# A change to a kernel

A Trainium2 kernel in raw Bass. Each change is traced through the code before it is run; then its result is given, and at the end why.

## The inputs

From the reference program:

~~~python
D_MODEL = 1024
BATCH = 1
SEQ = 256
DEPTH = 2
DEC_BATCH = 8
DEC_SEQ = 1
PAST_LEN = 1024
PAGE_SIZE = 128
N_A_LAYERS = DEPTH // 2
N_B_LAYERS = DEPTH - N_A_LAYERS
CHUNK = 128
D_SGU = 2 * D_MODEL
SGU_GROUPS = 8
SGU_GROUP_DIM = D_SGU // SGU_GROUPS
N_HEADS = 16
QK_NOPE_DIM = 128
QK_ROPE_DIM = 64
V_HEAD_DIM = 128
Q_LORA_RANK = 384
KV_LORA_RANK = 256
ROPE_THETA = 10000.0
D_FF = -(-8 * D_MODEL // (3 * 256)) * 256
ATTN_SCALE = (QK_NOPE_DIM + QK_ROPE_DIM) ** -0.5
EPS = 1e-6
Q_BLOCK = 128
kernel_name = "yoco_chunk_sgu_mla_decoder_step"
_drawn_inputs = setup_inputs
def setup_inputs(seed: int = 0) -> dict:
    key = jax.random.key(seed)
    ks = jax.random.split(key, 26)
    f32 = jnp.float32
    def w(k, shape, fan_in):
        return jax.random.normal(k, shape, f32) * fan_in ** -0.5
    def gain(k, shape):
        return 1.0 + 0.05 * jax.random.normal(k, shape, f32)
    n_pages = PAST_LEN // PAGE_SIZE
    n_used = DEC_BATCH * n_pages
    n_phys = n_used + max(1, n_used // 4)
    perm = jax.random.permutation(ks[3], n_phys)[:n_used]
    page_table = perm.reshape(DEC_BATCH, n_pages).astype(jnp.int32)
    return {
        "x_prompt": jax.random.normal(ks[0], (BATCH, SEQ, D_MODEL), f32),
        "x_sample": jax.random.normal(ks[1], (DEC_BATCH, DEC_SEQ, D_MODEL), f32),
        "cache_kv_latent": jax.random.normal(ks[2], (n_phys, PAGE_SIZE, KV_LORA_RANK), f32),
        "cache_k_rope": jax.random.normal(ks[4], (n_phys, PAGE_SIZE, QK_ROPE_DIM), f32),
        "page_table": page_table,
        "norm_mix": gain(ks[5], (DEPTH, D_MODEL)),
        "sgu_w_in": w(ks[6], (N_A_LAYERS, D_MODEL, 2 * D_SGU), D_MODEL),
        "sgu_v_norm": gain(ks[7], (N_A_LAYERS, D_SGU)),
        "sgu_w_s": 0.5 * w(ks[8], (N_A_LAYERS, SGU_GROUPS, CHUNK, CHUNK), CHUNK),
        "sgu_b_s": 1.0 + 0.1 * jax.random.normal(ks[9], (N_A_LAYERS, SGU_GROUPS, CHUNK), f32),
        "sgu_w_out": w(ks[10], (N_A_LAYERS, D_SGU, D_MODEL), D_SGU),
        "norm_ffn": gain(ks[11], (DEPTH, D_MODEL)),
        "ffn_w_in": w(ks[12], (DEPTH, D_MODEL, 2 * D_FF), D_MODEL),
        "ffn_w_out": w(ks[13], (DEPTH, D_FF, D_MODEL), D_FF),
        "kv_norm": gain(ks[14], (D_MODEL,)),
        "w_dkv": w(ks[15], (D_MODEL, KV_LORA_RANK + QK_ROPE_DIM), D_MODEL),
        "kv_latent_norm": gain(ks[16], (KV_LORA_RANK,)),
        "w_uk": w(ks[17], (KV_LORA_RANK, N_HEADS, QK_NOPE_DIM), KV_LORA_RANK),
        "w_uv": w(ks[18], (KV_LORA_RANK, N_HEADS, V_HEAD_DIM), KV_LORA_RANK),
        "w_dq": w(ks[19], (N_B_LAYERS, D_MODEL, Q_LORA_RANK), D_MODEL),
        "q_norm": gain(ks[20], (N_B_LAYERS, Q_LORA_RANK)),
        "w_uq": w(ks[21], (N_B_LAYERS, Q_LORA_RANK, N_HEADS * (QK_NOPE_DIM + QK_ROPE_DIM)), Q_LORA_RANK),
        "w_o": w(ks[22], (N_B_LAYERS, N_HEADS * V_HEAD_DIM, D_MODEL), N_HEADS * V_HEAD_DIM),
        "final_norm": gain(ks[23], (D_MODEL,)),
    }
def setup_inputs(seed=0):
    import zlib
    import numpy as np
    out = dict(_drawn_inputs(seed))
    spreads = {}
    factors = {'q_norm': 8.0}
    for name, (base, spread) in spreads.items():
        noise = np.random.default_rng([zlib.crc32(name.encode()), seed]).standard_normal(out[name].shape)
        drawn = base * np.exp(spread * noise) if base else spread * noise
        out[name] = __import__('jax').numpy.asarray(drawn.astype(out[name].dtype))
    for name, factor in factors.items():
        out[name] = (out[name] * factor).astype(out[name].dtype)
    return out
~~~

## The kernel

This version passes the check below. Parts that the changes do not touch are left out, as marked.

~~~python
from contextlib import ExitStack
import numpy as np
import concourse.bass as bass
from concourse import mybir
F32 = mybir.dt.float32
F32R = mybir.dt.float32r
I32 = mybir.dt.int32
ACT = mybir.ActivationFunctionType
ALU = mybir.AluOpType
AX = mybir.AxisListType.X
P = 128
D = 1024
NP_, NS = 256, 8
T = NP_ + NS
# ... lines 15 to 20 left out
H = 16
PAIRS = H // 2
# ... lines 23 to 44 left out
for _name, _chunks, _slabs in (("v", KS, KS), ("u", KS, KS), ("so", KD, 2 * KD), ("fi0", 0, 2 * KF),
                               ("fo0", KD, FO * KD), ("dq", KQ, KQ), ("kv", 3, 3), ("qa", 0, 3 * PAIRS * KQ // BLK), ("pr", 0, PAIRS),
# ... lines 47 to 57 left out
def wait(eng, sem, c, i=0, k=0):
    if isinstance(i, int):
        if c + k * i > 0:
            eng.wait_ge(sem, c + k * i)
    else:
        eng.wait_ge(sem, i * k + c if k else c)
def build(nc, xT, w_stream, w_uv, gains, v_gain, lat_gain, q_gain, wsT, ws00_in, bs, cosT, sinT, w_ukT, pages, table,
          y_out, c_out, kr_out, v_out):
    with ExitStack() as ctx:
        def sb(name, shape, dt=F32, c=ctx):
            return c.enter_context(nc.sbuf_tensor(name, shape, dt))
        def sem(name):
            return ctx.enter_context(nc.semaphore(name))
        ps = ctx.enter_context(nc.psum_tensor("ps", [P, 8, 512], F32))
# ... lines 72 to 93 left out
        off_diag = sb("off_diag", [NS, NS, H])
        on_diag = sb("on_diag", [NS, NS, H])
        strips = sb("strips", [P, H])
# ... lines 97 to 109 left out
            ws00 = sb("ws00", [P, GROUPS, 1], c=a)
            vs = sb("vs", [P, KS, NS], c=a)
            mbs = sb("mbs", [P, KS, NS], c=a)
            yv = sb("yv", [P, NS + 2], c=a)
            Rv = sb("Rv", [P, NS + 2], c=a)
            vthi = sb("vthi", [P, KS, 2, P], F32R, a)
            vtlo = sb("vtlo", [P, KS, 2, P], F32R, a)
            u = sb("u", [P, 4, T], c=a)
            ghi = sb("ghi", [P, KS, T], F32R, a)
            glo = sb("glo", [P, KS, T], F32R, a)
        with ExitStack() as f:
            ahi = sb("ahi", [P, KF, T], F32R, f)
            alo = sb("alo", [P, KF, T], F32R, f)
            f_end = sb("f_end", [P, 1], c=f)
        with ExitStack() as g:
            x2_gap = sb("x2_gap", [P, X2_AT], c=g)
            x2hi = sb("x2hi", [P, KD, T], F32R, g)
# ... lines 127 to 140 stand in the diff
        qns = sb("qns", [P, H, NS])
        swap = work[:, 6, 0:P]
        def parts(x):
            x = x.rearrange("p a b -> p (a b)")
            return (x[:, 0:3 * T].rearrange("p (a b) -> p a b", a=3),
                    x[:, 0:2 * NP_].rearrange("p (a b) -> p a b", a=2),
                    x[:, 3 * T:3 * T + 6 * P].rearrange("p (a b) -> p a b", a=2),
                    x[:, 3 * T + 6 * P:3 * T + 6 * P + 2 * NP_].rearrange("p (a b) -> p a b", a=2))
        cqhi, vhi, pthi, khi = parts(xhi[:])
        cqlo, vlo, ptlo, klo = parts(xlo[:])
        acc = ps[:, 5, 0:T]
        Rq = tt[:, 2, :]
        pr = tt[:].rearrange("p a t -> p (a t)")[:, 0:6 * P].rearrange("p (e k) -> p e k", e=2)
        ps_ = sq[:].rearrange("p a t -> p (a t)")[:, 0:2 * P]
        pT = sq[:].rearrange("p a t -> p (a t)")[:, 2 * P:4 * P].rearrange("p (b k) -> p b k", b=2)
        flat = work[:].rearrange("p a t -> p (a t)")
        os_ = flat[:, 0:NS * LAT].rearrange("p (s c) -> p s c", s=NS)
        qlt = flat[:, 0:4 * LAT].rearrange("p (a c) -> p a c", a=4)
        qrs = flat[:, 7 * T:7 * T + PAIRS * NS].rearrange("p (a s) -> p a s", a=PAIRS)
        last_pages = pg[:, BUFS - 1].rearrange("p g k -> p (g k)")
        ukT = last_pages[:, 0:H * LAT].rearrange("p (h c) -> p h c", h=H)
        uvraw = last_pages[:, 0:H * LAT].rearrange("p (h v) -> p h v", v=P)
# ... lines 163 to 168 left out
        dd, ww = by_strip(room(NS, 5 * H)), by_strip(room(NS, 5 * H))
        lw = room(NS, 4 * H).rearrange("p (j h) -> p j h", j=4)
        l4, ll, rr, wn, mn, nsn = (room(NS, H) for _ in range(6))
        wt = room(NS, P).rearrange("p (j h) -> p j h", j=4)
        wnd = room(NS, NS * H).rearrange("p (s h) -> p s h", s=NS)
        nst = room(NS, NS * H).rearrange("p (s h) -> p s h", s=NS)
        cNs = room(NS, LAT)
        selw = room(P, NS * H).rearrange("p (s h) -> p s h", s=NS)
        ols = room(P, KL * H * NS).rearrange("p (c h s) -> p c h s", c=KL, h=H)
        ov = room(P, 4 * P)
        olt = room(P, 2 * LAT)
        raw_ready = [sem(f"raw_ready{r}") for r in range(RING)]
        raw_first, hi_first, lo_first, xg_done = map(sem, ("raw_first", "hi_first", "lo_first", "xg_done"))
        h_in = [sem(f"h_in{q}") for q in range(KD // 2)]
        gains_in, sgu_in, rope_in, uk_in, uv_in, tab_in = map(
            sem, ("gains_in", "sgu_in", "rope_in", "uk_in", "uv_in", "tab_in"))
        pages_ready = [sem(f"pages_ready{r}") for r in range(BUFS)]
        v_saved, ckr_saved, y_saved = map(sem, ("v_saved", "ckr_saved", "y_saved"))
        const_done, wsm_done = map(sem, ("const_done", "wsm_done"))
        hi_ready, lo_ready, slab_used = map(sem, ("hi_ready", "lo_ready", "slab_used"))
        psum_read = sem("psum_read")
        sq_done, acc_done, sum_done, root_done, norm_step, rms_ready = map(
            sem, ("sq_done", "acc_done", "sum_done", "root_done", "norm_step", "rms_ready"))
        xhi_done, xlo_done = map(sem, ("xhi_done", "xlo_done"))
        gelu_done, wshi_done, wslo_done, vsr_done, vs_done, vt_done, vthi_done, vtlo_done = map(
            sem, ("gelu_done", "wshi_done", "wslo_done", "vsr_done", "vs_done", "vt_done", "vthi_done", "vtlo_done"))
        mix_done, mixr_done, mbs_done, gt_done, ghi_done, glo_done = map(
# ... lines 196 to 203 stand in the diff
        q_done, qnhi_done, qlow_done, rope_cos, rope_sin, rope_swap, qr_done, qrhi_done, qrlo_done = map(
            sem, ("q_done", "qnhi_done", "qlow_done", "rope_cos", "rope_sin", "rope_swap", "qr_done", "qrhi_done", "qrlo_done"))
        qns_done, qrs_done, qsr_done, ql_done, qla_done, qlb_done, qlt_done, qsla_done, qslb_done = map(
            sem, ("qns_done", "qrs_done", "qsr_done", "ql_done", "qla_done", "qlb_done", "qlt_done", "qsla_done",
                  "qslb_done"))
        k_done, khi_done, klo_done, vhi_done, vlo_done = map(
            sem, ("k_done", "khi_done", "klo_done", "vhi_done", "vlo_done"))
        sc_done, max_done, nm_done, exp_done, ri_done, pn_done, pt_done, pthi_done, ptlo_done = map(
            sem, ("sc_done", "max_done", "nm_done", "exp_done", "ri_done", "pn_done", "pt_done", "pthi_done", "ptlo_done"))
        pv_done, ohi_done, olo_done = map(sem, ("pv_done", "ohi_done", "olo_done"))
        ssc_done, snm_done, sexp_done, spt_done, ptc_done, spv_done, os_done = map(
            sem, ("ssc_done", "snm_done", "sexp_done", "spt_done", "ptc_done", "spv_done", "os_done"))
        new_done, nst_done, nsn_done, cns_done, wz_done, mn_done, dd_done, ww_done, sum_step, wt_done = map(
            sem, ("new_done", "nst_done", "nsn_done", "cns_done", "wz_done", "mn_done", "dd_done", "ww_done",
                  "sum_step", "wt_done"))
        wnd_done, wtt_done, selw_done, ol_done, olc_done, olt_done, ols_done, uvs_done, ov_done, ovt_done, ohis_done, olos_done = map(
            sem, ("wnd_done", "wtt_done", "selw_done", "ol_done", "olc_done", "olt_done", "ols_done", "uvs_done", "ov_done", "ovt_done",
                  "ohis_done", "olos_done"))
        y_done, hg_done = map(sem, ("y_done", "hg_done"))
# ... lines 223 to 235 left out
        def kr_ready(e):
            e.wait_ge(kr_done, 1)
        def turned_bank(p):
            return ps[:, 5 if p % 2 else 3, 0:T]
# ... lines 240 to 303 left out
        def _(pool):
# ... lines 305 to 337 left out
            for sign in (1, -1):
                pool.affine_select(out=off_diag[:], in_=off_diag[:], compare_op=ALU.is_ge, fill=NEG, base=0,
                                   pattern=[[-sign, NS], [0, H]], channel_multiplier=sign).then_inc(const_done, 1)
                pool.affine_select(out=on_diag[:], in_=on_diag[:], compare_op=ALU.is_ge, fill=0.0, base=0,
                                   pattern=[[-sign, NS], [0, H]], channel_multiplier=sign).then_inc(const_done, 1)
                pool.wait_ge(const_done, 13 if sign == 1 else 15)
            for j in range(4):
                pool.affine_select(out=strips[:], in_=strips[:], compare_op=ALU.not_equal, fill=1.0, base=-32 * j,
                                   pattern=[[-1, H]], channel_multiplier=1).then_inc(const_done, 1)
                pool.wait_ge(const_done, 16 + j)
            splits(1, AHEAD)
            for z in range(4):
                pool.tensor_copy(swap[:, 32 * z:32 * z + 32], ident[:, 32 * (z ^ 1):32 * (z ^ 1) + 32]).then_inc(swap_done, 1)
# ... lines 351 to 366 left out
        def _(act):
            def split(c, i=0, k=0):
# ... lines 369 to 372 left out
                act.activation(whi[:, c % RING, :], raw[:, c % RING, :], ACT.Copy).then_inc(hi_ready, 1)
# ... lines 374 to 388 left out
            def prepare(name, m, i=0, k=0):
# ... lines 390 to 393 left out
                else:
                    act.wait_ge(sq_done, SQ0[NQ[name]] + m + 1)
                    act.activation(h[:, at, :], h[:, at, :], ACT.Copy, scale=gn[:, G[name], at, :]).then_inc(hg_done, 1)
            def gained(name, at):
                act.activation(xhi[:, at, :], h[:, at, :], ACT.Copy,
                               scale=gn[:, G[name], at, :]).then_inc(xhi_done, 1)
                if name == "mix1":
                    act.activation(x2hi[:, at, :], h[:, at, :], ACT.Copy,
# ... lines 402 to 405 left out
            def first_high(m):
                act.wait_ge(xg_done, m + 1)
                act.activation(xhi[:, m, :], ps[:, XB[m % 3], 0:T], ACT.Copy).then_inc(xhi_done, 1)
            act.wait_ge(raw_first, 16)
            act.activation(whi[:, 0, 0:SLAB // 2], raw[:, 0, 0:SLAB // 2], ACT.Copy).then_inc(hi_first, 1)
# ... lines 411 to 413 left out
            act.activation(whi[:, 0, SLAB // 2:SLAB], raw[:, 0, SLAB // 2:SLAB], ACT.Copy).then_inc(hi_ready, 1)
# ... lines 415 to 426 left out
            def vt_hi(u_, i):
                wait(act, vt_done, u_ + 1, i, 4)
                act.activation(vthi[:, i * 4 + u_].rearrange("p a b -> p (a b)"), ps[:, 6 + u_ % 2, 0:NP_],
                               ACT.Copy).then_inc(vthi_done, 1)
            def v_chunk(u_, i):
# ... lines 432 to 437 left out
                act.activation(vsr[:, i * 4 + u_, :], v[:, u_ % 4, NP_:T], ACT.Copy).then_inc(vsr_done, 1)
# ... lines 439 to 458 left out
            def mixing_high(half):
                for c in range(2):
                    act.activation(wshi[:, c, 4 * half:4 * half + 4], wsraw[:, 4 * half:4 * half + 4], ACT.Copy,
# ... lines 462 to 470 left out
            def u_chunk(u_, i, ahead=True):
# ... lines 472 to 475 left out
                act.activation(ghi[:, i * 4 + u_, :], ps[:, 4 + u_ % 4, 0:T], ACT.Copy).then_inc(ghi_done, 1)
# ... lines 477 to 494 left out
            def ffn_in(layer):
                s0, n0 = STAGES[f"fi{layer}"]
                A0 = KF * layer
                def pair(w, i):
# ... lines 499 to 504 left out
                    act.activation(ahi[:, i * 2 + w, :], ps[:, (n0 + 2 * w + 1) % BANKS, 0:T],
                                   ACT.Copy).then_inc(ahi_done, 1)
# ... lines 507 to 521 left out
            for d in range(KQ):
                split(s0 + d + AHEAD)
                act.wait_ge(cqr_done, d + 1)
                square(NQ["q"], d, ps[:, d, 0:T])
            s0, n0 = STAGES["kv"]
            split(s0 + AHEAD)
            root("q")
            split(s0 + 1 + AHEAD)
            act.wait_ge(lat_done, 1)
            square(NQ["lat"], 0, ps[:, 6, 0:T])
            act.wait_ge(gqs_done, 1)
            for d in range(KQ):
                act.wait_ge(cqs_done, d + 1)
                act.activation(cqhi[:, d, :], ps[:, d, 0:T], ACT.Copy, scale=gq[:, d, :]).then_inc(cqhi_done, 1)
            act.wait_ge(lat_done, 2)
            square(NQ["lat"], 1, ps[:, 7, 0:T])
            split(s0 + 2 + AHEAD)
            def splits_up_to(c, done):
                for x in range(done, c):
                    split(x)
# ... lines 542 to 548 stand in the diff
                    x = 3 * p + 1 + e
                    done = splits_up_to(QA_S + KQ * x // BLK + AHEAD + 1, done)
                    wait_query(act, x)
                    act.activation(qns[:, 2 * p + e, :], ps[:, 1 + e, NP_:T], ACT.Copy).then_inc(qns_done, 1)
                    act.activation(ohi[:, 2 * p + e, :], ps[:, 1 + e, 0:T], ACT.Copy).then_inc(qnhi_done, 1)
                return done
# ... lines 555 to 564 stand in the diff
            for g in range(1, PAIRS // 2):
                turned_queries(2 * g - 2)
                turned_queries(2 * g - 1)
                done = queries(2 * g, done)
                if g == 1:
                    act.wait_ge(c_done, KL)
                    act.activation(cThi[:], ps[:, 6:8, 0:NP_], ACT.Copy).then_inc(cthi_done, 1)
                    act.activation(cT[:], ps[:, 6:8, 0:T], ACT.Copy).then_inc(ct_done, 1)
                done = queries(2 * g + 1, done)
            turned_queries(PAIRS - 2)
            turned_queries(PAIRS - 1)
            def keys_high(p):
                act.wait_ge(k_done, p + 1)
                act.wait_ge(sc_done, 2 * p)
                act.activation(khi, key_views(4), ACT.Copy).then_inc(khi_done, 1)
            def values_high(p):
                act.wait_ge(slab_used, PR_S + p + 1)
                act.wait_ge(pv_done, p)
                act.activation(vhi, key_views(1), ACT.Copy).then_inc(vhi_done, 1)
# ... lines 584 to 588 left out
            def turned_high(p, e):
                act.wait_ge(pt_done, 2 * p + e + 1)
                act.wait_ge(pv_done, p)
                act.activation(pthi[:, e, :], ps[:, 2 + e, 0:3 * P], ACT.Copy).then_inc(pthi_done, 1)
            def heads_high(p):
                act.wait_ge(pv_done, p + 1)
                act.activation(ohi[:, 2 * p:2 * p + 2, 0:NP_], key_views(0), ACT.Copy).then_inc(ohi_done, 1)
# ... lines 596 to 600 left out
            def sample_turned(s):
                act.wait_ge(spt_done, s + 1)
                act.wait_ge(spv_done, s)
                act.activation(pT, key_views(6)[:, :, 0:P], ACT.Copy).then_inc(ptc_done, 1)
            def sample_out(s):
                act.wait_ge(spv_done, s + 1)
                act.activation(os_[:, s, :], ps[:, 7, 0:LAT], ACT.Copy).then_inc(os_done, 1)
            keys_high(0)
            act.wait_ge(ql_done, 1)
            act.activation(qlt[:, 0:2, :], key_views(6), ACT.Copy).then_inc(qla_done, 1)
            for p in range(PAIRS):
                exponentials(p, 0)
                if p == 0:
                    act.wait_ge(qlt_done, 1)
                    act.activation(qsl[:, 0].rearrange("p s (g j) -> p s g j", j=4),
                                   ps[:, 6, :].rearrange("p (g j s) -> p s g j", g=4, j=4)[:, 0:NS],
                                   ACT.Copy).then_inc(qsla_done, 1)
# ... lines 618 to 620 left out
                if p == PAIRS - 1:
                    act.wait_ge(uvs_done, 1)
                    act.activation(ov, ps[:, 6, :], ACT.Copy).then_inc(ov_done, 1)
# ... lines 624 to 626 left out
                if p == JOIN + 1:
                    act.wait_ge(ol_done, 1)
                    act.activation(olt, ps[:, 7, :], ACT.Copy).then_inc(olc_done, 1)
# ... lines 630 to 633 left out
                if p < PAIRS - 1:
                    keys_high(p + 1)
                else:
                    act.wait_ge(ovt_done, 1)
                    act.activation(ohi[:, :, NP_:T], ps[:, 4, :].rearrange("p (h s) -> p h s", h=H)[:, :, 0:NS],
                                   ACT.Copy).then_inc(ohis_done, 1)
# ... lines 640 to 655 left out
        def _(dve):
            def lo_of(out, full, hi):
                return dve.tensor_tensor(out, full, hi.bitcast(F32), ALU.subtract)
            def add_square(q, m, i=0, k=0):
# ... lines 660 to 669 left out
                dve.tensor_tensor(total[:] if last else acc, acc, sq[:, m % 2, :], ALU.add).then_inc(acc_done, 1)
            def inverse_root(name, R):
                refined(NQ[name], ps[:, 4, 0:T], yr[:], R[:])
            def refined(q, square, y, R):
                dve.wait_ge(root_done, q + 1)
                n = NORMS[q][1]
                dve.scalar_tensor_tensor(out=square, in0=square, scalar=n * EPS, in1=y, op0=ALU.add,
# ... lines 677 to 681 left out
                dve.scalar_tensor_tensor(out=R, in0=square, scalar=1.5, in1=y, op0=ALU.add,
# ... lines 683 to 700 left out
            def first_low(m):
                dve.wait_ge(xhi_done, m + 1)
                lo_of(xlo[:, m, :], ps[:, XB[m % 3], 0:T], xhi[:, m, :]).then_inc(xlo_done, 1)
# ... lines 704 to 716 left out
            def vt_lo(u_, i):
                at = i * 4 + u_
                wait(dve, vthi_done, u_ + 1, i, 4)
                lo_of(vtlo[:, at].rearrange("p a b -> p (a b)"), ps[:, 6 + u_ % 2, 0:NP_],
# ... lines 721 to 744 left out
            def mixing_low(half):
                g = slice(4 * half, 4 * half + 4)
# ... lines 747 to 763 left out
            dve.tensor_tensor(by_group(mbs[:]), by_group(mbs[:]), bsb[:, :, 0:1].broadcast_to([P, GROUPS, 2 * NS]),
                              ALU.add).then_inc(mbs_done, 1)
            dve.wait_ge(mbs_done, 2)
            scaled_u(2, 0)
            def gate(u_, i):
# ... lines 769 to 771 left out
                dve.tensor_copy(ps[:, bank, NP_:T], mbs[:, at, :]).then_inc(mbc_done, 1)
                mixed = ps[:, bank, 0:NP_].rearrange("p (a t) -> p a t", a=2)
                dve.scalar_tensor_tensor(out=mixed, in0=mixed, scalar=gv[:, at, :],
                                         in1=bsb[:, i * 2 + u_ // 2, :].unsqueeze(1).broadcast_to([P, 2, P]),
                                         op0=ALU.mult, op1=ALU.add).then_inc(mixr_done, 1)
# ... lines 777 to 780 left out
            def u_chunk(u_, i, ahead=True):
# ... lines 782 to 786 left out
                lo_of(glo[:, at, :], ps[:, 4 + u_ % 4, 0:T], ghi[:, at, :]).then_inc(glo_done, 1)
# ... lines 788 to 796 left out
            def residual(stage, name, per):
                s0, n0 = STAGES[stage]
                def chunk(m, i, k):
                    at = i * k + m if k else m
                    wait(dve, slab_used, s0 + per * (m + 1), i, per * k)
                    dve.tensor_tensor(h[:, at, :], ps[:, (n0 + m) % BANKS, 0:T], h[:, at, :],
                                      ALU.add).then_inc(psum_read, 1)
# ... lines 804 to 806 left out
            def ffn_in(layer):
                s0, n0 = STAGES[f"fi{layer}"]
                A0 = KF * layer
                def pair(w, i):
# ... lines 811 to 815 left out
                    dve.tensor_tensor(up, up, Ra[:], ALU.mult).then_inc(usc_done, 1)
                    wait(dve, usc_done, A0 + w + 1, i, 2)
                    wait(dve, silu_done, A0 + w + 1, i, 2)
                    dve.tensor_tensor(up, up, sq[:, w % 2, :], ALU.mult).then_inc(act_done, 1)
                    wait(dve, ahi_done, A0 + w + 1, i, 2)
                    lo_of(alo[:, i * 2 + w, :], up, ahi[:, i * 2 + w, :]).then_inc(alo_done, 1)
                inverse_root(f"ffn{layer}", Ra)
                if layer == 0:
                    dve.wait_ge(v_saved, 16)
                else:
                    dve.wait_ge(ckr_saved, 32)
                for w in range(2):
                    pair(w, 0)
                with dve.Fori(1, KF // 2) as i:
                    for w in range(2):
                        pair(w, i)
            residual("so", "ffn0", 2)
# ... lines 833 to 842 stand in the diff
            for d in range(KQ):
                dve.wait_ge(slab_used, s0 + d + 1)
                dve.tensor_tensor(ps[:, d, 0:T], ps[:, d, 0:T], Ra[:], ALU.mult).then_inc(cqr_done, 1)
                add_square(NQ["q"], d)
            s0, n0 = STAGES["kv"]
            def latent(e):
                dve.wait_ge(slab_used, s0 + e + 1)
                c = ps[:, 6 + e, 0:T]
                dve.tensor_tensor(c, c, Ra, ALU.mult).then_inc(lat_done, 1)
            latent(0)
            inverse_root("q", Rq)
            def normed(d):
                dve.tensor_tensor(ps[:, d, 0:T], ps[:, d, 0:T], Rq, ALU.mult).then_inc(cqs_done, 1)
            def normed_low(d):
                dve.wait_ge(cqs_done, d + 1)
                dve.wait_ge(cqhi_done, d + 1)
                dve.scalar_tensor_tensor(out=cqlo[:, d, :], in0=ps[:, d, 0:T], scalar=gq[:, d, :],
                                         in1=cqhi[:, d, :].bitcast(F32), op0=ALU.mult,
                                         op1=ALU.subtract).then_inc(cqlo_done, 1)
# ... lines 862 to 865 left out
            normed(2)
            normed_low(1)
            normed_low(2)
            latent(1)
            for e in range(KL):
                add_square(NQ["lat"], e)
            kp = ps[:, 3, 0:T]
            dve.wait_ge(slab_used, s0 + 3)
            dve.tensor_tensor(kp, kp, Ra, ALU.mult).then_inc(krs_done, 1)
            dve.wait_ge(krs_done, 1)
            dve.wait_ge(cqlo_done, KQ)
            dve.tensor_tensor(Ra, kp, sinb, ALU.mult).then_inc(krsin_done, 1)
            dve.tensor_tensor(tt[:, 0, :], kp, cosb, ALU.mult).then_inc(psum_read, KQ + 3)
            def keys_turned():
                dve.wait_ge(krswap_done, 1)
                dve.wait_ge(psum_read, QA_N)
                dve.tensor_tensor(ps[:, 5, 0:T], ps[:, 5, 0:T], tt[:, 0, :], ALU.add).then_inc(krsum_done, 1)
# ... lines 883 to 892 stand in the diff
                    chunk = ps[:, 6 + c, 0:T]
                    dve.scalar_tensor_tensor(out=chunk, in0=chunk, scalar=gl[:, c, :], in1=Rc, op0=ALU.mult,
                                             op1=ALU.mult).then_inc(c_done, 1)
            def latents_low():
                dve.wait_ge(cthi_done, 1)
                dve.wait_ge(ct_done, 1)
                dve.wait_ge(c_done, KL)
                lo_of(cTlo[:], ps[:, 6:8, 0:NP_], cThi[:]).then_inc(ctlo_done, 1)
            def query_rope(p):
                wait_query(dve, 3 * p)
                if p > 1:
                    dve.wait_ge(rope_swap, p - 1)
                    dve.wait_ge(qr_done, p - 1)
                dve.tensor_tensor(tt[:, 1 + p % 2, :], ps[:, 0, 0:T], sinb, ALU.mult).then_inc(rope_sin, 1)
                dve.tensor_tensor(sq[:, p % 2, :], ps[:, 0, 0:T], cosb, ALU.mult).then_inc(rope_cos, 1)
            def query_low(p, e):
                dve.wait_ge(qnhi_done, 2 * p + e + 1)
                lo_of(olo[:, 2 * p + e, :], ps[:, 1 + e, 0:T], ohi[:, 2 * p + e, :]).then_inc(qlow_done, 1)
            def query_turned(p):
                dve.wait_ge(rope_cos, p + 1)
# ... lines 913 to 920 stand in the diff
            keys_turned()
            inverse_root("lat", Rc)
            keys_turned_low()
            query_rope(1)
            query_low(1, 0)
            query_low(1, 1)
            for g in range(1, PAIRS // 2):
                query_turned(2 * g - 2)
                query_turned(2 * g - 1)
                query_rope(2 * g)
                query_turned_low(2 * g - 2)
                query_turned_low(2 * g - 1)
                if g == 1:
                    latents()
                query_low(2 * g, 0)
                query_low(2 * g, 1)
                query_rope(2 * g + 1)
                query_low(2 * g + 1, 0)
                if g == 1:
                    latents_low()
                if g == 2:
                    dve.memset(qsr[ROPE:P, 0], 0.0).then_inc(qsr_done, 1)
                    dve.memset(qsr[0:ROPE, 1], 0.0).then_inc(qsr_done, 1)
                query_low(2 * g + 1, 1)
            for p in (PAIRS - 2, PAIRS - 1):
                query_turned(p)
            for p in (PAIRS - 2, PAIRS - 1):
                query_turned_low(p)
            def keys_low(p):
                dve.wait_ge(khi_done, p + 1)
# ... lines 951 to 962 stand in the diff
                                    qrs[64 * e:64 * e + 64]).then_inc(qsr_done, 1)
            def values_low(p):
                dve.wait_ge(vhi_done, p + 1)
                dve.wait_ge(pv_done, p)
                lo_of(vlo, key_views(1), vhi).then_inc(vlo_done, 1)
            def maximum(p, e):
                dve.wait_ge(sc_done, 2 * p + e + 1)
                if p:
                    dve.wait_ge(pt_done, 2 * p + e - 1)
                for part, (lo, hi_) in enumerate(((0, P), (P, 3 * P))):
                    dve.tensor_tensor_reduce(out=pr[:, e, lo:hi_], in0=ps[:, 2 + e, lo:hi_], in1=mask[:, lo:hi_], scale=1.0,
                                             scalar=NEG, op0=ALU.add, op1=ALU.max,
                                             accum_out=mxh[:, e, part:part + 1]).then_inc(max_done, 1)
                dve.wait_ge(max_done, 2 * (2 * p + e) + 2)
                dve.tensor_scalar(nmh[:, e, :], mxh[:, e, :], -1.0, None, ALU.mult).then_inc(nm_done, 1)
            def normal(p, e):
                dve.wait_ge(exp_done, 2 * (2 * p + e) + 2)
# ... lines 980 to 984 left out
            def turned_low(p, e):
                dve.wait_ge(pthi_done, 2 * p + e + 1)
                dve.wait_ge(pv_done, p)
                lo_of(ptlo[:, e, :], ps[:, 2 + e, 0:3 * P], pthi[:, e, :]).then_inc(ptlo_done, 1)
            def heads_low(p):
                dve.wait_ge(ohi_done, p + 1)
                lo_of(olo[:, 2 * p:2 * p + 2, 0:NP_], key_views(0), ohi[:, 2 * p:2 * p + 2, 0:NP_]).then_inc(olo_done, 1)
# ... lines 992 to 994 left out
            maxima, sums = (ps[0:NS, 5, x * P:(x + 1) * P].rearrange("p (j h) -> p j h", j=4)[:, :, 0:H] for x in (1, 2))
            def differences():
# ... lines 997 to 1000 left out
                dve.tensor_tensor(nst, ps[0:NS, 5, 0:P].rearrange("p (s h) -> p s h", s=NS), off_diag[:],
                                  ALU.add).then_inc(nst_done, 1)
# ... lines 1003 to 1009 left out
                dve.tensor_tensor(dd[:, 0:4, :], mn.unsqueeze(1).broadcast_to([NS, 4, H]), maxima,
                                  ALU.subtract).then_inc(dd_done, 1)
                dve.tensor_tensor(dd[:, 4, :], mn, nsn, ALU.subtract).then_inc(dd_done, 1)
            def weights():
# ... lines 1014 to 1016 left out
                dve.tensor_reduce(l4, lw.rearrange("p j h -> p h j"), AX, ALU.add).then_inc(sum_step, 1)
                dve.wait_ge(sum_step, 2)
                dve.tensor_tensor(ll, l4, ww[:, 4, :], ALU.add).then_inc(sum_step, 1)
# ... lines 1020 to 1023 left out
                dve.tensor_tensor(wt[:, :, 0:H], ww[:, 0:4, :], rr.unsqueeze(1).broadcast_to([NS, 4, H]),
# ... lines 1025 to 1027 left out
                dve.tensor_tensor(wnd, on_diag[:], wn.unsqueeze(1).broadcast_to([NS, NS, H]), ALU.mult).then_inc(wnd_done, 1)
            def spread():
                dve.wait_ge(wtt_done, 1)
                dve.tensor_tensor(selw, strips[:].unsqueeze(1).broadcast_to([P, NS, H]),
                                  ps[:, 5, 3 * P:3 * P + NS].unsqueeze(2).broadcast_to([P, NS, H]),
                                  ALU.mult).then_inc(selw_done, 1)
            for p in range(PAIRS):
# ... lines 1035 to 1051 left out
                if p < PAIRS - 1:
                    keys_low(p + 1)
                else:
                    dve.wait_ge(ohis_done, 1)
                    lo_of(olo[:, :, NP_:T], ps[:, 4, :].rearrange("p (h s) -> p h s", h=H)[:, :, 0:NS],
                          ohi[:, :, NP_:T]).then_inc(olos_done, 1)
                if p == JOIN:
                    differences()
                if p == JOIN + 1:
                    dve.wait_ge(olt_done, 1)
                    dve.tensor_copy(ols, ps[:, 5, :].rearrange("p (c s k) -> p c k s", c=KL, s=NS)[:, :, 0:H]).then_inc(
# ... lines 1063 to 1075 left out
        def _(pe):
            def passes(out, whi_, wlo_, mhi, mlo, start, stop):
                pe.matmul(out, whi_, mhi, start=start, stop=False)
                pe.matmul(out, whi_, mlo, start=False, stop=False)
                return pe.matmul(out, wlo_, mhi, start=False, stop=stop)
            def main(c, n, blocks, rhs, i=0, ks=0, kn=0, ready=None, part=None, bank_free=True, bank=None):
# ... lines 1082 to 1084 left out
                for b in range(*part or (blocks,)):
# ... lines 1086 to 1090 left out
                    w = slice(j * P, j * P + P)
                    last = passes(out, whi[:, s % RING, w], wlo[:, s % RING, w], *rhs(b), b == 0, b == blocks - 1)
# ... lines 1093 to 1110 left out
            for b in range(KD // 2):
                pe.wait_ge(xlo_done, b + 1)
                w = slice(b * P, b * P + P)
# ... lines 1114 to 1119 left out
            for b in range(KD // 2, KD):
                pe.wait_ge(xlo_done, b + 1)
                w = slice(b * P, b * P + P)
                last = passes(ps[:, 0, 0:T], whi[:, 0, w], wlo[:, 0, w], *x_of(b), False, b == KD - 1)
# ... lines 1124 to 1135 left out
            def mix(u_, i):
# ... lines 1137 to 1139 left out
                for c in range(2):
                    last = passes(ps[:, 4 + u_ % 4, c * P:c * P + P], vthi[:, at, c, :], vtlo[:, at, c, :],
# ... lines 1142 to 1149 left out
            pe.matmul(ps[:, 4, 0:NS], ones[:], total[:, NP_:T], start=True, stop=True)
# ... lines 1151 to 1214 left out
            def query_chunk(p, z):
                x = 3 * p + z
                if p == 0:
                    pe.wait_ge(cqlo_done, z + 1)
# ... lines 1219 to 1221 left out
                    pe.wait_ge(qlow_done, 2 * p - 2 + z)
                for b in range(KQ):
                    at = KQ * x + b
                    s, j = QA_S + at // BLK, at % BLK
                    if j == 0:
                        pe.wait_ge(lo_ready, s + 1)
                    if x == 0:
                        pe.wait_ge(cqlo_done, b + 1)
                    w = slice(j * P, j * P + P)
                    last = passes(ps[:, z, 0:T], whi[:, s % RING, w], wlo[:, s % RING, w],
                                  cqhi[:, b, :], cqlo[:, b, :], b == 0, b == KQ - 1)
                    if j == BLK - 1:
                        last.then_inc(slab_used, 1)
                    elif b == KQ - 1:
                        last.then_inc(q_done, 1)
            def query_swap(p):
                pe.wait_ge(rope_sin, p + 1)
# ... lines 1239 to 1248 stand in the diff
                    query_chunk(p, z)
            queries(0)
            pe.wait_ge(cqs_done, KQ)
            norm_sum("lat")
            pe.wait_ge(krsin_done, 1)
            pe.wait_ge(swap_done, 4)
            pe.matmul(ps[:, 5, 0:T], swap, Ra, start=True, stop=True).then_inc(krswap_done, 1)
            queries(1)
            for p in range(2, PAIRS, 2):
                query_swap(p - 2)
                query_swap(p - 1)
                queries(p)
                queries(p + 1)
            query_swap(PAIRS - 2)
            query_swap(PAIRS - 1)
            def keys(p, e):
                s = (PR_S + p) % RING
# ... lines 1266 to 1268 left out
                for c in range(KL):
                    w = slice((KL * e + c) * P, (KL * e + c + 1) * P)
                    last = passes(ps[:, 4, e * NP_:(e + 1) * NP_], whi[:, s, w], wlo[:, s, w], cThi[:, c, :],
# ... lines 1272 to 1274 left out
            def values(p):
                s = (PR_S + p) % RING
                if p:
                    pe.wait_ge(vlo_done, p)
                if p == JOIN + 1:
                    pe.wait_ge(cns_done, 1)
                for kb in range(2):
                    for c in range(KL):
                        w = slice((4 + 2 * c) * P, (6 + 2 * c) * P)
                        k = slice(kb * P, kb * P + P)
                        last = passes(ps[:, 1, kb * NP_:(kb + 1) * NP_], cThi[:, c, k], cTlo[:, c, k], whi[:, s, w],
                                      wlo[:, s, w], c == 0, c == KL - 1)
                last.then_inc(slab_used, 1)
            def scores(p):
                pe.wait_ge(klo_done, p + 1)
                if p:
                    pe.wait_ge(ptlo_done, 2 * p)
                for e in range(2):
                    for lo, width, q0 in ((0, P, 0), (P, 2 * P, P)):
                        out = ps[:, 2 + e, lo:lo + width]
# ... lines 1295 to 1302 stand in the diff
                for b in range(3):
                    last = pe.transpose(ps[:, 2 + e, b * P:b * P + P], pr[:, e, b * P:b * P + P], ident[:])
                last.then_inc(pt_done, 1)
            def attend(p):
                if p:
                    pe.wait_ge(olo_done, p)
                pe.wait_ge(vlo_done, p + 1)
                for e in range(2):
                    pe.wait_ge(ptlo_done, 2 * p + e + 1)
                    w = slice(e * P, e * P + P)
                    passes(ps[:, 0, e * NP_:(e + 1) * NP_], vhi[:, 0, w], vlo[:, 0, w], pthi[:, e, 0:NP_],
                           ptlo[:, e, 0:NP_], True, False)
                    last = passes(ps[:, 0, e * NP_ + P:(e + 1) * NP_], vhi[:, 1, w], vlo[:, 1, w],
                                  pthi[:, e, NP_:3 * P], ptlo[:, e, NP_:3 * P], False, True)
                last.then_inc(pv_done, 1)
            def sample_queries():
                pe.wait_ge(zero_done, 1)
                pe.wait_ge(ct_done, 1)
                pe.wait_ge(ctlo_done, 1)
                pe.wait_ge(qns_done, H)
# ... lines 1323 to 1336 left out
            def sample_scores(s):
# ... lines 1338 to 1345 left out
                def strip(j):
                    return ps[32 * j:32 * j + H, 5, 0:2 * P].rearrange("p (g k) -> p g k", g=2)
# ... lines 1348 to 1363 left out
            def sample_attend(s):
# ... lines 1365 to 1367 left out
                for b in range(2):
                    for j in range(4):
                        last = pe.matmul(ps[32 * j:32 * j + H, 7, 0:LAT], pT[:, b, 32 * j:32 * j + H],
                                         pg[:, s % BUFS, 2 * j + b, KEYT:PAGE], start=b == 0, stop=b == 1)
                last.then_inc(spv_done, 1)
            def totals():
                pe.wait_ge(sexp_done, NS)
                pe.wait_ge(vlo_done, JOIN + 1)
                for c in range(KL):
                    pe.matmul(ps[0:NS, 5, 0:P], cT[:, c, NP_:T], qsl[:, c].rearrange("p s h -> p (s h)"), start=c == 0,
                              stop=False)
                pe.matmul(ps[0:NS, 5, 0:P], kr[:, NP_:T], qsr[:, 0].rearrange("p s h -> p (s h)"), start=False, stop=True)
                pe.transpose(ps[0:NS, 5, P:2 * P], nms[:], ident[:])
                pe.transpose(ps[0:NS, 5, 2 * P:3 * P], rss[:], ident[:])
                for c in range(KL):
                    last = pe.transpose(ps[0:NS, 1, c * P:(c + 1) * P], cT[:, c, NP_:T], ident[:])
# ... lines 1384 to 1388 left out
            def sample_latents():
# ... lines 1390 to 1393 left out
                for a in range(2):
                    for j in range(4):
                        pe.matmul(ps[32 * j:32 * j + H, 7, a * LAT:(a + 1) * LAT], wnd[:, 4 * a + j, :], cNs, start=True,
                                  stop=False)
                    for j in range(4):
                        last = pe.matmul(ps[32 * j:32 * j + H, 7, a * LAT:(a + 1) * LAT], selw[:, 4 * a + j, :],
# ... lines 1400 to 1410 left out
                pe.wait_ge(uv_in, 16)
                pe.wait_ge(ols_done, 1)
                for g in range(4):
                    for c in range(KL):
                        for j in range(4):
                            hd = 4 * g + j
                            last = pe.matmul(ps[32 * j:32 * j + NS, 6, g * P:(g + 1) * P], ols[:, c, hd, :],
                                             uvraw[:, KL * hd + c, :], start=c == 0, stop=c == KL - 1)
                last.then_inc(uvs_done, 1)
            def turn_sample_heads():
                pe.wait_ge(klo_done, PAIRS)
                pe.wait_ge(ov_done, 1)
                for g in range(4):
                    last = pe.transpose(ps[:, 4, g * P:(g + 1) * P], ov[:, g * P:(g + 1) * P], ident[:])
                last.then_inc(ovt_done, 1)
            pe.wait_ge(ctlo_done, 1)
            for e in range(2):
# ... lines 1428 to 1435 stand in the diff
                    turn_sample_queries()
                if p and END[p - 1] is not None:
                    turn_probs(END[p - 1])
                if p == JOIN + 1:
                    turn_weights()
                if p == PAIRS - 1:
                    sample_heads()
                values(p)
                if p and END[p - 1] is not None:
                    sample_attend(END[p - 1])
                if MID[p] is not None:
                    sample_scores(MID[p])
                if p == JOIN + 1:
                    sample_latents()
                for e in range(2):
                    turn(p, e)
                    if p < PAIRS - 1:
                        keys(p + 1, e)
                if p == PAIRS - 1:
# ... lines 1455 to 1482 left out
def kernel(**inputs):
# ... lines 1484 to 1496 left out
    w_uq = x["w_uq"][0].reshape(KQ, P, H, NOPE + ROPE)
    blocks = []
    for p in range(PAIRS):
# ... lines 1500 to 1503 left out
    uk, uv = (x[w].reshape(KL, P, H, P).transpose(2, 0, 1, 3) for w in ("w_uk", "w_uv"))
    for p in range(PAIRS):
# ... lines 1506 to 1515 left out
    pos = np.concatenate([np.arange(NP_, dtype=f32), np.full(NS, PAST, f32)])
# ... lines 1517 to 1519 left out
    arrays = {
        "xT": np.concatenate([x["x_prompt"].reshape(NP_, D), x["x_sample"].reshape(NS, D)]).T,
        "w_stream": w_stream,
        "w_uv": x["w_uv"].reshape(KL, P, H, P).transpose(1, 2, 0, 3).reshape(P, H * KL, P),
# ... lines 1524 to 1550 left out
    return (y[:NP_][None], y[NP_:][:, None], c[:NP_][None], krot[:NP_][None], c[NP_:][:, None], krot[NP_:][:, None],
            v[None, :, None])
~~~

## The check

Each version is built for the chip and then run in the instruction-level simulator with its race detector on. The run must end, and the outputs must be finite and agree with the reference within bounds. A version can fail by a data race, a semaphore race, a deadlock, NaN or inf, wrong values, a read of memory that it has not written, or a refusal by the build. The simulator fills memory that was never written with NaN and refuses most reads of bytes that still belong to an earlier tile. The race detector takes semaphore waits and drains, with what follows from them, as order. Queue order serves between TensorE's matmuls and transposes, except in the row-tile case below; on another engine it does not order a compute instruction's write after an earlier compute instruction's read, whatever the distance. It also counts as data races, when nothing orders them, two engines on one PSUM bank and 32-partition quadrant, reads included; two matmuls from different row tiles of one tiling mode into one bank and quadrant; and two Pool instructions in which different Q7 cores both read or both write the same 16 partitions, the cores being counted from each operand's start partition. A wait on an engine's compute instruction covers its earlier compute instructions. Most reads of SBUF or PSUM bytes last written under another tensor's name are refused, padding included.

## Change 1, to the kernel above

~~~diff
--- before.py
+++ after.py
@@ -127,14 +127,13 @@
             x2lo = sb("x2lo", [P, KD, T], F32R, g)
         ohi = sb("ohi", [P, H, T], F32R)
         olo = sb("olo", [P, H, T], F32R)
-        qrhi = sb("qrhi", [P, PAIRS, T], F32R)
-        qrlo = sb("qrlo", [P, PAIRS, T], F32R)
+        qrb = sb("qrb", [P, H, NP_], F32R)
         cT = sb("cT", [P, KL, T])
         kr = sb("kr", [P, T])
         cThi = sb("cThi", [P, KL, NP_], F32R)
         cTlo = sb("cTlo", [P, KL, NP_], F32R)
-        krzhi = sb("krzhi", [P, 2, NP_], F32R)
-        krzlo = sb("krzlo", [P, 2, NP_], F32R)
+        krhi = sb("krhi", [P, NP_], F32R)
+        krlo = sb("krlo", [P, NP_], F32R)
         pg = sb("pg", [P, BUFS, PAGES, PAGE])
         qsl = sb("qsl", [P, KL, NS, H])
         qsr = sb("qsr", [P, 2, NS, H])
@@ -196,8 +195,8 @@
             sem, ("mix_done", "mixr_done", "mbs_done", "gt_done", "ghi_done", "glo_done"))
         mbc_done, gsc_done, usc_done = map(sem, ("mbc_done", "gsc_done", "usc_done"))
         silu_done, act_done, ahi_done, alo_done = map(sem, ("silu_done", "act_done", "ahi_done", "alo_done"))
-        swap_done, cqr_done, lat_done, cqs_done, cqhi_done, cqlo_done, krs_done, krsin_done, krswap_done, krsum_done, kr_done, krz_done, krhi_done, krlo_done = map(
-            sem, ("swap_done", "cqr_done", "lat_done", "cqs_done", "cqhi_done", "cqlo_done", "krs_done", "krsin_done", "krswap_done", "krsum_done", "kr_done", "krz_done", "krhi_done",
+        swap_done, cqr_done, lat_done, cqs_done, cqhi_done, cqlo_done, krs_done, krsin_done, krswap_done, krsum_done, kr_done, krhi_done, krlo_done = map(
+            sem, ("swap_done", "cqr_done", "lat_done", "cqs_done", "cqhi_done", "cqlo_done", "krs_done", "krsin_done", "krswap_done", "krsum_done", "kr_done", "krhi_done",
                   "krlo_done"))
         gqs_done, c_done, ct_done, cthi_done, ctlo_done, zero_done = map(
             sem, ("gqs_done", "c_done", "ct_done", "cthi_done", "ctlo_done", "zero_done"))
@@ -542,7 +541,10 @@
                 return max(c, done)
             def turned_queries(p):
                 act.wait_ge(qr_done, p + 1)
-                act.activation(qrhi[:, p, :], turned_bank(p), ACT.Copy).then_inc(qrhi_done, 1)
+                act.activation(qrs[:, p, :], turned_bank(p)[:, NP_:T], ACT.Copy).then_inc(qrs_done, 1)
+                for e in range(2):
+                    r = slice(64 * e, 64 * e + 64)
+                    act.activation(qrb[r, 2 * p + e, :], turned_bank(p)[r, 0:NP_], ACT.Copy).then_inc(qrhi_done, 1)
             def queries(p, done):
                 done = splits_up_to(QA_S + KQ * 3 * p // BLK + AHEAD + 1, done)
                 for e in range(2):
@@ -555,10 +557,7 @@
             done = queries(0, QA_S + AHEAD)
             root("lat")
             act.wait_ge(krsum_done, 1)
-            act.wait_ge(krz_done, 4)
-            for e in range(2):
-                act.activation(krzhi[64 * e:64 * e + 64, e, :], ps[64 * e:64 * e + 64, 5, 0:NP_],
-                               ACT.Copy).then_inc(krhi_done, 1)
+            act.activation(krhi[:], ps[:, 5, 0:NP_], ACT.Copy).then_inc(krhi_done, 1)
             act.activation(kr[:], ps[:, 5, 0:T], ACT.Copy).then_inc(kr_done, 1)
             done = queries(1, done)
             table(ACT.Exp)
@@ -833,10 +832,6 @@
             ffn_in(0)
             residual("fo0", "mix1", FO)
             s0, n0 = STAGES["dq"]
-            for e in range(2):
-                other = slice(64 * (1 - e), 64 * (1 - e) + 64)
-                dve.memset(krzhi[other, e, :].bitcast(F32), 0.0).then_inc(krz_done, 1)
-                dve.memset(krzlo[other, e, :].bitcast(F32), 0.0).then_inc(krz_done, 1)
             dve.wait_ge(rope_in, 64)
             dve.tensor_scalar(gq[:], gq[:], SCALE, None, ALU.mult).then_inc(gqs_done, 1)
             inverse_root("mix1", Ra)
@@ -883,10 +878,8 @@
             def keys_turned_low():
                 dve.wait_ge(krsum_done, 1)
                 kr_ready(dve)
-                for e in range(2):
-                    dve.wait_ge(krhi_done, e + 1)
-                    lo_of(krzlo[64 * e:64 * e + 64, e, :], ps[64 * e:64 * e + 64, 5, 0:NP_],
-                          krzhi[64 * e:64 * e + 64, e, :]).then_inc(krlo_done, 1)
+                dve.wait_ge(krhi_done, 1)
+                lo_of(krlo[:], ps[:, 5, 0:NP_], krhi[:]).then_inc(krlo_done, 1)
             def latents():
                 dve.wait_ge(rms_ready, NQ["lat"] + 1)
                 for c in range(KL):
@@ -913,8 +906,10 @@
                 dve.wait_ge(rope_swap, p + 1)
                 dve.tensor_tensor(turned_bank(p), turned_bank(p), sq[:, p % 2, :], ALU.add).then_inc(qr_done, 1)
             def query_turned_low(p):
-                dve.wait_ge(qrhi_done, p + 1)
-                lo_of(qrlo[:, p, :], turned_bank(p), qrhi[:, p, :]).then_inc(qrlo_done, 1)
+                for e in range(2):
+                    dve.wait_ge(qrhi_done, 2 * p + e + 1)
+                    r, other = slice(64 * e, 64 * e + 64), slice(64 - 64 * e, 128 - 64 * e)
+                    lo_of(qrb[other, 2 * p + e, :], turned_bank(p)[r, 0:NP_], qrb[r, 2 * p + e, :]).then_inc(qrlo_done, 1)
             query_rope(0)
             query_low(0, 0)
             query_low(0, 1)
@@ -951,12 +946,9 @@
                 dve.wait_ge(sc_done, 2 * p)
                 lo_of(klo, key_views(4), khi).then_inc(klo_done, 1)
             keys_low(0)
-            dve.wait_ge(qrlo_done, PAIRS)
-            dve.tensor_tensor(qrs, qrhi[:, :, NP_:T].bitcast(F32), qrlo[:, :, NP_:T].bitcast(F32),
-                              ALU.add).then_inc(qrs_done, 1)
             dve.wait_ge(ql_done, 2)
             dve.tensor_copy(qlt[:, 2:4, :], key_views(7)).then_inc(qlb_done, 1)
-            dve.wait_ge(qrs_done, 1)
+            dve.wait_ge(qrs_done, PAIRS)
             for z in range(2):
                 for e in range(2):
                     dve.tensor_copy(qsr[64 * z:64 * z + 64, z].rearrange("p s (a e) -> p a s e", e=2)[:, :, :, e],
@@ -1239,10 +1231,10 @@
                 if p == 0:
                     pe.wait_ge(psum_read, QA_N)
                 elif p == 1:
-                    pe.wait_ge(krlo_done, 2)
+                    pe.wait_ge(krlo_done, 1)
                     kr_ready(pe)
                 else:
-                    pe.wait_ge(qrlo_done, p - 1)
+                    pe.wait_ge(qrlo_done, 2 * p - 2)
                 pe.matmul(turned_bank(p), swap, tt[:, 1 + p % 2, :], start=True, stop=True).then_inc(rope_swap, 1)
             def queries(p):
                 for z in range(3):
@@ -1295,8 +1287,8 @@
                         qs = slice(q0, q0 + P)
                         passes(out, ohi[:, 2 * p + e, qs], olo[:, 2 * p + e, qs], khi[:, e, 0:width], klo[:, e, 0:width],
                                True, False)
-                        last = passes(out, qrhi[:, p, qs], qrlo[:, p, qs], krzhi[:, e, 0:width], krzlo[:, e, 0:width],
-                                      False, True)
+                        pe.matmul(out, qrb[:, 2 * p + e, qs], krhi[:, 0:width], start=False, stop=False)
+                        last = pe.matmul(out, qrb[:, 2 * p + e, qs], krlo[:, 0:width], start=False, stop=True)
                     last.then_inc(sc_done, 1)
             def turn(p, e):
                 pe.wait_ge(pn_done, 2 * (2 * p + e) + 2)
@@ -1428,8 +1420,8 @@
                 keys(0, e)
             sample_queries()
             pe.wait_ge(qlow_done, 2 * PAIRS)
-            pe.wait_ge(qrlo_done, PAIRS)
-            pe.wait_ge(krlo_done, 2)
+            pe.wait_ge(qrlo_done, H)
+            pe.wait_ge(krlo_done, 1)
             for p in range(PAIRS):
                 scores(p)
                 if p == 0:
~~~

### Trace

1. The diff, in order.
- `qrhi`, `qrlo` `[P, 8, 264]` become `qrb` `[P, 16, 256]`. `krzhi`, `krzlo` `[P, 2, 256]` become `krhi`, `krlo` `[P, 256]`.
- Semaphore `krz_done` goes.
- ACT `turned_queries`: one copy becomes a `qrs[:, p, :]` copy plus two 64-row copies into `qrb`. `qrs_done` now reaches 8 and `qrhi_done` 16.
- ACT key copy: one copy of bank 5 into `krhi`. `krhi_done` reaches 1.
- DVE: four `krz` memsets removed.
- DVE `keys_turned_low`: one full subtraction. `krlo_done` reaches 1.
- DVE `query_turned_low`: two 64-row subtractions that write the opposite half of `qrb`. `qrlo_done` reaches 16.
- DVE: the `qrs` add and its wait are removed; the later wait becomes `qrs_done >= 8`.
- PE `query_swap`: thresholds `krlo_done` 1 and `qrlo_done` 2p-2.
- PE `scores`: three-pass rope product becomes two matmuls. The last hunk waits 16 and 1.

2. Arithmetic. The old code took key rows 0..63 of bank 5 for e=0 and rows 64..127 for e=1, against query rows of the same half, so the rotated key stands in both halves. New `qrb[:, 2p+e]` holds hi in rows r and lo in the opposite rows. With `krhi` the product is hi·khi + lo·khi, and with `krlo` it is hi·klo + lo·klo. The old three passes gave all but lo·klo. For e=1, r = 64..127 and `other = slice(0, 64)`; for e=0, other = 64..128. Every row of each slot is written, and both key halves contribute one head each. The values agree to a tiny term.

3. Can an engine write another half than it reads? The existing `dve.tensor_copy(qsr[64 * z:...], qrs[64 * e:...])` crosses halves with z != e and 64 rows. The new subtraction has one PSUM input and one SBUF input, both starting at r, so the two-SBUF-input hang described in the Trainium skill's "VectorE: DVE Perf Modes" needs an operand pair that is absent. Outputs are SBUF, and `qrb`, `krhi`, `krlo` are F32R as matmul operands were before.

4. PSUM conflict inside `turned_bank(p)`. For p=0 (bank 3), ACT reads all rows cols 256..263, then rows 0..63, then rows 64..127. DVE with e=0 waits `qrhi_done >= 1`, which covers the `qrs` read, and reads rows 0..63 while ACT may read rows 64..127. Those are quadrants 0-1 against 2-3, and "PSUM — Partial Sum Buffer" in the Trainium skill puts a collision at bank and quadrant. DVE e=1 waits 2. The SBUF sides: DVE writes `qrb[64:128, 0]`, ACT writes `qrb[64:128, 1]`, different slots. DVE e=1 reads `qrb[64:128, 1]` after `qrhi_done` 2.

5. Reuse of the turned banks. `query_swap(2)` waits `qrlo_done >= 2`, both subtractions of p=0. `query_swap(3)` waits 4, both of p=1. `query_swap(7)` waits 12, all through p=5. Each implies the ACT reads of that p, the `qrs` one included, since it precedes the `qrhi_done` increments on ACT. For p=1, bank 5: DVE `keys_turned_low` runs after `krhi_done` 1 and `kr_ready`, so both ACT reads ended before DVE reads bank 5, and PE waits `krlo_done` 1 and `kr_ready`.

6. Deadlock? At g=1 DVE does `query_turned(0)`, `query_turned(1)`, `query_rope(2)`, then the lows. PE issues swaps 0 and 1, `queries(2)`, `queries(3)`, then `query_swap(2)`. `query_rope(2)` needs only `queries(2)` work, `rope_swap >= 1` and `qr_done >= 1`. ACT needs `qr_done` 1 and 2, given before it. At g=3 the last swaps 6 and 7 wait `qrlo_done` 10 and 12, given by `query_turned_low(4)` and `(5)`. Totals: 8 pairs x 2 = 16 = H, matching the final wait.

7. Final PE waits. `qrlo_done >= H` covers all writes to `qrb`, through DVE's wait on `qrhi_done` 16. `krlo_done >= 1` covers `krhi` and `krlo`. In `scores`, the accumulation opens with `passes(..., True, False)`, goes on with start=False, and the second matmul stops, all in queue order on full-height operands.

8. `qrs` is now written earlier and by ACT. It lies at `flat[:, 1848:1912]`, slot 7 of `work`. `swap` is `work[:, 6, 0:P]`, 1584..1711, disjoint. `qlt` is 0..1023, disjoint. `os_` covers 0..2047 and overlaps, but its ACT writes follow `spv_done`, which follows scores built on `qsr`, as before. Does anything live occupy slot 7 when `turned_queries(0)` runs at g=1? `Rc` is live then, read by `latents()` after `query_turned_low(1)`, and its definition, like that of `Ra`, `sinb` and `cosb`, is in left-out lines. The printed code does not decide this; no fault can be based on it.

9. DVE reading `qrs`: the wait for 8 covers all ACT copies. Layout: partition half e of slot p is head 2p+e, the same as the old sum. The value is now the full fp32 instead of hi + lo. The `qsr` targets are unchanged.

10. Removed waits. `dve.wait_ge(qrlo_done, PAIRS)` stood before the `qlt` copy. Could that copy now overtake a DVE read in slots 1..3? It waits `ql_done >= 2`, which PE raises after `query_swap(7)`. That swap waited `rope_sin` 8, and DVE had passed the earlier latent work by then. ACT's `qr_done` 8 also precedes the first score through `qrlo_done` 16, so `pr` over `tt` and `ps_` over `sq` stay ordered. `krz_wait` on ACT protected only the zero halves, which no longer exist.

11. Placement. `qrb` takes 16384 bytes against 16896, and the keys 2048 against 4096, so `pg` and later tensors move down by 2560 bytes. `x2hi` and `x2lo` (16896 bytes) stay at `X2_AT`. Do they now meet something live? Before `pg` the tensors sum to 62048 bytes before and 59488 after. Region f ends near 46468. The old memsets of `krz` (57952..62048) came when x2 held live data, and 46468..57952 is too small for x2, so x2 lay inside `pg`. Relative to `pg` it now stands 2560 bytes later, away from lower page slots. If it ran past `pg`, it would meet `qsl`, `qsr`, `qns`, whose printed writes follow the kv products on PE. The page load gates and any pool zeroing are left out.

12. Names: a key tensor written only after `krsum_done`, which follows all kv products, cannot harm x2 either. `qrb` is first written at g=1, later than those.

13. Weighing. No printed line gives a race, deadlock or unwritten read. The riskiest new access is ACT's early `qrs` write into `work` slot 7. Its printed neighbours `swap` and `qlt` are disjoint, and the reader is closed by `dve.wait_ge(qrs_done, PAIRS)`, while the home of `Rc` stays unseen. Next is the half-crossing write of `qrb`, closed by `qrhi_done` 2p+e+1 and by `qrlo_done >= H`. The forecast is a pass, with residual doubt on slot 7 and the shifted addresses.

Verdict before the run: it passes the check (chance of passing: 77 in 100).

### Result

The version passed the check. It also gave the right result on a Trainium2 chip.

## Why change 1 passed

A near version deadlocked:

~~~text
DeadlockException: Deadlock detected!
simulate(): machine quiescent with 27 timeline(s) still parked — deadlock:
  core 0 I-1583: parked on SemWait { wait: SyncWait { sync_type: semaphore, id: 126, ant_name: Some("hi_ready"), wait_mode: sem_ge_reg, wait_value: None, wait_reg: Some("Pool_tmp_1580") }, receive_overhead_ns: 35 }
  core 0 I-2442: parked on SemWait { wait: SyncWait { sync_type: semaphore, id: 203, ant_name: Some("nm_done"), wait_mode: sem_ge_imm, wait_value: Some(1), wait_reg: None }, receive_overhead_ns: 8 }
[cut]
~~~

From that version to this one:

~~~diff
--- before.py
+++ after.py
@@ -1422,5 +1422,5 @@
             pe.wait_ge(qlow_done, 2 * PAIRS)
             pe.wait_ge(qrlo_done, H)
-            pe.wait_ge(krlo_done, 2)
+            pe.wait_ge(krlo_done, 1)
             for p in range(PAIRS):
                 scores(p)
~~~

The easiest place to break is the count of `krlo_done`. The old `keys_turned_low` raised it twice, once for each half. The new one raises it once, in `lo_of(krlo[:], ps[:, 5, 0:NP_], krhi[:]).then_inc(krlo_done, 1)`, and no other printed line raises it. Two PE waits therefore had to fall from 2 to 1: the one in `query_swap` for p == 1, and `pe.wait_ge(krlo_done, 1)` before the score loop.

The near version differs only in that last wait, left at 2. The semaphore stays at 1, so PE never issues `scores(0)` and `sc_done` stays 0. `maximum(0, 0)` waits for `sc_done` 1, so `nm_done` is never raised. This matches the instruction parked on `nm_done` with value 1, likely ACT's first exponential. The register wait on `hi_ready` is likely Pool's, starved of ACT's later splits. The printed part of the message does not show the PE wait itself.

The rule comes from the code: a threshold above the total of a semaphore's increments is never met. The other recounted total agrees: `qrlo_done` gets 2 for each of 8 pairs, 16 = `H`.

The trace in hindsight. The forecast was right. Steps 5 and 7 decide it: one increment of `krlo_done` meets both PE waits, and 16 of `qrlo_done` meet `H`. Step 10 has a wrong name: "`krz_wait` on ACT"; the removed wait was on `krz_done`, for 4. Step 2 ends with a false clause: in the new `scores` the key halves do not serve one head each, since every head multiplies both halves, one against its hi rows and the other against its lo rows; the sums given earlier in that step are right. Step 8 left open where `Rc` lies, and step 11 guessed the place of x2 with `X2_AT` and the page gates unprinted; the pass settles both doubts for this layout, and the chip result also agrees. The recounted sums hold: 62048 and 59488 bytes before `pg`, a shift of 2560, and `qrs` at 1848..1911 in `work`.

To carry over. When per-half instructions are merged or split, recount the semaphore's total increments and compare it with every wait on it, including a repeated wait far from the changed block.
